# A change to a kernel

A Trainium2 kernel in raw Bass. Each change is traced through the code before it is run; then its result is given, and at the end why.

## The inputs

From the reference program:

~~~python
D_MODEL = 1024
BATCH = 1
SEQ = 128
DEPTH = 2
DEC_BATCH = 1
DEC_SEQ = 1024
PAST_LEN = 128
GRID_W = 64
N_MIXERS = 2
EXPAND = 2
D_INNER = EXPAND * D_MODEL
N_HEADS = 8
HEAD_DIM = D_INNER // (2 * N_HEADS)
V_DIM = 2 * HEAD_DIM
AXIS_DIM = HEAD_DIM // 2
ROPE_BASE = 10000.0
N_FOURIER_GROUPS = 8
FOURIER_GROUP_DIM = D_INNER // N_FOURIER_GROUPS
N_FOURIER_LAYERS = (DEPTH + 1) // 2
N_ATTN_LAYERS = DEPTH // 2
Q_BLOCK = 128
EPS = 1e-6
LAMBDA_STD = 0.1
kernel_name = 'hybrid_fnet_diffattn_dit_step'
_drawn_inputs = setup_inputs
def setup_inputs(seed: int = 0) -> dict:
    key = jax.random.key(seed)
    ks = jax.random.split(key, 19)
    nrm = jax.random.normal
    f32 = jnp.float32
    return {
        'x_prompt': nrm(ks[0], (BATCH, SEQ, D_MODEL), f32),
        'x_sample': nrm(ks[1], (DEC_BATCH, DEC_SEQ, D_MODEL), f32),
        'cache_k': nrm(ks[2], (DEC_BATCH, N_ATTN_LAYERS, PAST_LEN, N_HEADS, 2 * HEAD_DIM), f32),
        'cache_v': nrm(ks[3], (DEC_BATCH, N_ATTN_LAYERS, PAST_LEN, N_HEADS, V_DIM), f32),
        'c': nrm(ks[4], (DEC_BATCH, D_MODEL), f32),
        'c_ctx': nrm(ks[5], (D_MODEL,), f32),
        'norm_g': 1.0 + 0.01 * nrm(ks[6], (DEPTH, D_MODEL), f32),
        'w_ada': 0.5 * D_MODEL ** -0.5 * nrm(ks[7], (DEPTH, D_MODEL, 3 * D_MODEL), f32),
        'b_ada': 0.01 * nrm(ks[8], (DEPTH, 3 * D_MODEL), f32),
        'w_in_fourier': D_MODEL ** -0.5 * nrm(ks[9], (N_FOURIER_LAYERS, D_MODEL, 2 * D_INNER), f32),
        'w_out_fourier': D_INNER ** -0.5 * nrm(ks[10], (N_FOURIER_LAYERS, D_INNER, D_MODEL), f32),
        'w_in_attn': D_MODEL ** -0.5 * nrm(ks[11], (N_ATTN_LAYERS, D_MODEL, 4 * D_INNER), f32),
        'w_out_attn': D_INNER ** -0.5 * nrm(ks[12], (N_ATTN_LAYERS, D_INNER, D_MODEL), f32),
        'lam_q1': LAMBDA_STD * nrm(ks[13], (N_ATTN_LAYERS, HEAD_DIM), f32),
        'lam_k1': LAMBDA_STD * nrm(ks[14], (N_ATTN_LAYERS, HEAD_DIM), f32),
        'lam_q2': LAMBDA_STD * nrm(ks[15], (N_ATTN_LAYERS, HEAD_DIM), f32),
        'lam_k2': LAMBDA_STD * nrm(ks[16], (N_ATTN_LAYERS, HEAD_DIM), f32),
        'subln_g': 1.0 + 0.01 * nrm(ks[17], (N_ATTN_LAYERS, V_DIM), f32),
        'final_norm_g': 1.0 + 0.01 * nrm(ks[18], (D_MODEL,), f32),
    }
def setup_inputs(seed=0):
    import zlib
    import numpy as np
    out = dict(_drawn_inputs(seed))
    spreads = {}
    factors = {'cache_k': 7.531,
     'cache_v': 6.55,
     'norm_g': 5.907,
     'b_ada': 4.032,
     'lam_q1': 64.0,
     'lam_k1': 64.0,
     'lam_q2': 7.231,
     'lam_k2': 7.907,
     'subln_g': 63.831,
     'final_norm_g': 32.638}
    for name, (base, spread) in spreads.items():
        noise = np.random.default_rng([zlib.crc32(name.encode()), seed]).standard_normal(out[name].shape)
        drawn = base * np.exp(spread * noise) if base else spread * noise
        out[name] = __import__('jax').numpy.asarray(drawn.astype(out[name].dtype))
    for name, factor in factors.items():
        out[name] = (out[name] * factor).astype(out[name].dtype)
    return out
~~~

## The kernel

This version passes the check below. Parts that the changes do not touch are left out, as marked.

~~~python
import math
from contextlib import ExitStack
import numpy as np
import concourse.bass as bass
from concourse import mybir
F32 = mybir.dt.float32
F32R = mybir.dt.float32r
ALU = mybir.AluOpType
ACT = mybir.ActivationFunctionType
AX = mybir.AxisListType
P = 128
D = 1024
DT = D // P
NS = 1024
NP = 128
T = NS + NP
CH = 384
NCH = T // CH
TT = T // P
H = 8
E = 2048
ET = E // P
UC = 256
# ... lines 24 to 26 left out
QUAD = 4 * P
HIGH = 168448
SLOTS = 578
# ... lines 30 to 35 left out
BANK = 512
def split3(ap):
    return ap.rearrange("p (a b) -> p a b", a=NCH)
def passes(w_hi, w_lo, x_hi, x_lo):
    return ((w_hi, x_hi), (w_hi, x_lo), (w_lo, x_hi))
# ... lines 41 to 44 left out
    def close_stage(self, nc):
        for semaphore in self.semaphores:
            nc.gpsimd.sem_clear(semaphore)
        for semaphore in self.cleared:
            nc.release_semaphore(semaphore)
        self.semaphores, self.cleared = [], self.semaphores
class InverseRms:
    def __init__(self, sh, sem, ps, name, first, stop, sum_bank, banks):
        self.sh, self.ps, self.first, self.stop, self.sum_bank, self.banks = sh, ps, first, stop, sum_bank, banks
        self.summed, self.rooted, self.inverted, self.spread, self.done = (
            sem(f"{name}_rms_{n}") for n in ("summed", "rooted", "inverted", "spread", "done"))
# ... lines 56 to 82 left out
    def __init__(self, nc, sh, q_d, k_d, past_k, v_d, past_v, g_d, y_d):
        self.q_d, self.k_d, self.past_k, self.g_d, self.y_d = q_d, k_d, past_k, g_d, y_d
        self.v_d, self.past_v = v_d, past_v
        self.q, self.k, at = [], [], sh.base
        for s in range(2):
            for what, size, into in (("q", NS, self.q), ("k", KEYS, self.k)):
                pair = []
                for part in ("hi", "lo"):
                    pair.append(nc.alloc_sbuf_tensor_at(f"a_{what}{s}_{part}", [P, 2, size], F32R, offset=at))
                    at += 4 * 2 * size
                into.append(pair)
        self.end = at
        self.arrived = [[nc.alloc_semaphore(f"a_qk_in{s}{half}") for half in range(2)] for s in range(2)]
        self.v = [[nc.alloc_sbuf_tensor_at(f"a_v{s}_{part}", [P, TT, UC], F32R, offset=sh.base + at + 4 * TT * UC * p)
                   for p, part in enumerate(("hi", "lo"))] for s, at in enumerate((125952, 88064))]
        self.v_arrived = [nc.alloc_semaphore(f"a_v_in{s}") for s in range(2)]
    def load(self, eng, n, s, half):
        arrived = self.arrived[s][half]
        for part in range(2):
            q, k = self.q[s][part][:, half, :].bitcast(F32), self.k[s][part][:, half, :].bitcast(F32)
            eng.dma_start(q, self.q_d[part][n, half][:, 0:NS]).then_inc(arrived, 16)
            eng.dma_start(k[:, 0:NS], self.k_d[part][n, half][:, 0:NS]).then_inc(arrived, 16)
            eng.dma_start(k[:, NS:KEYS], self.past_k[part][n, half]).then_inc(arrived, 16)
# ... lines 106 to 110 left out
class ProjectTiles:
    def __init__(self, nc, sh, w_src):
        def tile(name, shape, offset, dt=F32R):
            return nc.alloc_sbuf_tensor_at(f"p1_{name}", shape, dt, offset=sh.base + offset)
        self.w_src = w_src
        self.x = tile("x", [P, DT, 2 * CH], 49152, F32)
        self.x_late = tile("x_late", [P, DT, CH], 155648, F32)
        self.late_lo = tile("late_lo", [P, DT, CH], 155648)
        self.late_hi = tile("late_hi", [P, DT, CH], 167936)
        at = {(0, 1): (73728, 79872), (0, 0): (86016, 104448), (1, 0): (92160, 110592), (1, 1): (98304, 116736)}
        self.quarter = {key: tuple(tile(f"h{key[0]}{key[1]}_{part}", [P, DT // 2, CH], offset)
                                   for part, offset in zip(("hi", "lo"), offsets)) for key, offsets in at.items()}
        self.w_raw = tile("w_raw", [P, 2, DT * UC], 122880, F32)
        self.w = [[tile(f"w{s}_{part}", [P, DT, UC], offset + 8192 * k) for k, part in enumerate(("hi", "lo"))]
                  for s, offset in enumerate((139264, 49152))]
        self.x_in = [nc.alloc_semaphore(f"p1_x_in{c}") for c in range(NCH)]
        self.t_done, self.h_hi_done, self.h_lo_done = (nc.alloc_semaphore(f"p1_{n}") for n in ("t_done", "h_hi_done", "h_lo_done"))
        self.t_summed = nc.alloc_semaphore("p1_t_summed")
        self.raw_in = [nc.alloc_semaphore(f"p1_raw_in{s}") for s in range(2)]
        self.w_hi_done, self.w_lo_done = (nc.alloc_semaphore(f"p1_{n}") for n in ("w_hi_done", "w_lo_done"))
# ... lines 131 to 142 left out
    def load_w(self, eng, n):
        eng.dma_start(self.w_raw[:, n % 2, :], self.w_src[n]).then_inc(self.raw_in[n % 2], 16)
# ... lines 145 to 155 left out
class OutTiles:
    NR = 4
    AHEAD_D, LATE_D = (slice(0, 5), slice(7, 8)), slice(5, 7)
    def __init__(self, nc, sh, layer):
        def tile(name, shape, offset):
            return nc.alloc_sbuf_tensor_at(f"o{layer}_{name}", shape, F32, offset=sh.base + offset)
        self.y_raw = tile("y_raw", [P, self.NR, CH], 180224)
        self.w_raw = tile("w_raw", [P, 2, D], 186368)
        early = tile("x_early", [P, 6, CH], 194560)
        late = tile("x_late", [P, 2, CH], 186368)
        self.x = [early[:, d, :] for d in range(6)] + [late[:, d, :] for d in range(2)]
        self.sq = tile("sq", [P, CH], 203776)
        self.y_in = [nc.alloc_semaphore(f"o{layer}_y_in{s}") for s in range(self.NR)]
        self.w_in = [nc.alloc_semaphore(f"o{layer}_w_in{s}") for s in range(2)]
        self.x_out = [nc.alloc_semaphore(f"o{layer}_x_out{d}") for d in range(DT)]
    def begin(self, nc, sh, layer):
# ... lines 172 to 176 left out
        self.w_hi_done, self.w_lo_done, self.y_hi_done, self.y_lo_done = (
            nc.alloc_semaphore(f"o{layer}_{n}") for n in ("w_hi_done", "w_lo_done", "y_hi_done", "y_lo_done"))
# ... lines 179 to 182 left out
    def w_hi(self, act, e, ds=slice(0, DT)):
        act.wait_ge(self.w_in[e % 2], 16 * (e // 2 + 1))
        act.copy(self.w[:, ds, 0, e, :], self.raw(e, ds)).then_inc(self.w_hi_done, 1)
    def w_lo(self, dve, e, ds=slice(0, DT)):
# ... lines 187 to 198 left out
    def first_y_hi(self, act, e):
        act.wait_ge(self.y_in[e % self.NR], 16)
        act.copy(self.y_hi[:, e, :], self.y_raw[:, e % self.NR, :]).then_inc(self.y_hi_done, 1)
# ... lines 202 to 205 left out
    def load_y(self, eng, y_src, k, c, e):
        eng.dma_start(self.y_raw[:, k % self.NR, :], y_src[e][:, c * CH:(c + 1) * CH]).then_inc(self.y_in[k % self.NR], 16)
    def load_w(self, eng, w_src, e):
        eng.dma_start(self.w_raw[:, e % 2, :], w_src[e]).then_inc(self.w_in[e % 2], 16)
    def load(self, eng, y_src, w_src):
        for e in range(self.NR):
            self.load_y(eng, y_src, e, 0, e)
            if e < 2:
                self.load_w(eng, w_src, e)
XW = 1156
class FoldTiles:
# ... lines 217 to 222 stand in the diff
        d, odd = k % DT, k // DT
        return self.x[:, d, SLOTS * odd:SLOTS * (odd + 1)]
    def load_w(self, eng, w_u, j, q, d):
        eng.dma_start(self.w_raw[:, j % 3].rearrange("p a b -> p (a b)"), w_u[q, d]).then_inc(self.raw_in[j % 3], 16)
def modulated_gate(nc, sh, fold, x_in, cond, w_ada, b_ada, norm_g, lam_in, subln, final_g, ident, w_src, g_d, w_u):
    with ExitStack() as ctx:
        def at(name, shape, offset, dt=F32):
            return nc.alloc_sbuf_tensor_at(f"g_{name}", shape, dt, offset=sh.base + offset)
        def sem(name):
            return sh.own(nc.alloc_semaphore(f"g_{name}"))
# ... lines 233 to 236 left out
        rows = at("rows", [4, 2 * D], 74752)
        cond4 = at("cond4", [P, DT, 4], 148704, F32R)
        h_hi = at("h_hi", [P, DT, T + 2], 0, F32R)
        wada = at("wada", [P, 3, D], 36928)
        h_lo = at("h_lo", [P, DT, T + 2], 53408, F32R)
        w_raw = at("w_raw", [P, 2, DT * UC], 90336)
        w_hi = at("w_hi", [P, 2, DT, UC], 106720, F32R)
        w_lo = at("w_lo", [P, 2, DT, UC], 123104, F32R)
        stage = at("stage", [P, 2, T], 139488)
        sums = at("sums", [P, 8 * DT], 148704)
        cnd = at("cond", [P, DT, 2], 148960)
        lam4, lam2, elam = at("lam4", [P, 4], 149024), at("lam2", [P, 2], 149056), at("elam", [P, 2], 149088)
        x = fold.x
        first = at("first", [P, 2, 514], 49280)
        rest = at("rest", [P, 2, SLOTS - 512], 149120)
        lift = at("lift", [P, 2, 2], 149664)
        weighed = at("weighed", [P, 2, 2 * D], 189376)
        NQ = 2 * D // BANK
        ps = ctx.enter_context(nc.psum_tensor("g_ps", [P, 8, BANK], F32))
        TURNED, LAM, SUMS, SPREAD = 4, 5, 3, (7, 3, 7)
        cond_in, small_in = sem("cond_in"), sem("small_in")
        wada0_in = [sem(f"wada0_in{k}") for k in range(DT)]
        x_tile_in = [sem(f"x_in{k}") for k in range(DT)]
        silu_done = sem("silu_done")
# ... lines 261 to 266 stand in the diff
        scaled = [sem(f"scaled{s}") for s in range(2)]
        mod_turned = sem("mod_turned")
        mod_biased = sem("mod_biased")
# ... lines 270 to 274 left out
        rms_summed, rms_rooted, rms_inverted, rms_spread, rms_done = (
            sem(f"rms_{n}") for n in ("summed", "rooted", "inverted", "spread", "done"))
# ... lines 277 to 281 left out
        raw_in = [sem(f"raw_in{s}") for s in range(2)]
        hi_ready = [sem(f"hi_ready{s}") for s in range(2)]
        lo_ready = [sem(f"lo_ready{s}") for s in range(2)]
        proj_done = sem("proj_done")
# ... lines 286 to 290 left out
        summed = sem("summed")
        biased = sem("biased")
        modulated = sem("modulated")
# ... lines 294 to 301 left out
        SUM_UNITS = (3, 6)
        PER = DT
        GROUPS = len(SUM_UNITS) * PER
# ... lines 305 to 314 left out
        def _(sp):
# ... lines 316 to 320 left out
            for k in range(1, DT):
                sp.dma_start(wada0[:, k, :], w_ada[0, k][:, 0:2 * D]).then_inc(wada0_in[k], 16)
            sp.dma_start(w_raw[:, 0, :], w_src[0]).then_inc(raw_in[0], 16)
            for k in range(DT):
                sp.dma_start(x[:, k, 0:T], x_in[k]).then_inc(x_tile_in[k], 16)
            sp.dma_start(w_raw[:, 1, :], w_src[1]).then_inc(raw_in[1], 16)
            def load_wada(r):
                p, row, half = wada_part(r)
                layer, third = (1, half) if p == 0 else (1 - half, 2)
                sp.dma_start(wada[:, r % 3, :], w_ada[layer, row][:, third * D:(third + 1) * D]).then_inc(wada_in[r % 3], 16)
# ... lines 331 to 333 left out
            for n in range(H):
                if n + 2 < H:
                    sp.wait_ge(lo_ready[n % 2], n // 2 + 1)
                    sp.dma_start(w_raw[:, n % 2, :], w_src[n + 2]).then_inc(raw_in[n % 2], 16)
                for b, ranges in enumerate((ROWS0, ROWS1)):
                    for r in ranges[n]:
# ... lines 340 to 348 stand in the diff
        @block.tensor
        def _(pe):
            pe.wait_ge(ones_set, 2)
            pe.wait_ge(cond_split, 1)
            for k in range(DT):
                for q in range(NQ):
                    if q % 2 == 0:
                        pe.wait_ge(row_hi, 2 * k + q // 2 + 1)
                    pe.matmul(ps[0:4, q, :], cond4[:, k, :], wada0_hi[k % 2][:, q * BANK:(q + 1) * BANK],
                              start=(k == 0), stop=False, skip_group_check=True)
                for q in range(NQ):
                    if q % 2 == 0:
                        pe.wait_ge(row_lo, 2 * k + q // 2 + 1)
# ... lines 362 to 373 left out
            def square_sums():
                pe.wait_ge(ss_step, DT)
                for t in range(TT):
                    mm = pe.matmul(ps[:, SUMS, t:t + 1], sh.ss[:, t * P:(t + 1) * P], sh.ones[:, 0:1],
                                   start=(t == 0), stop=True, skip_group_check=True)
                mm.then_inc(rms_summed, 1)
# ... lines 380 to 405 left out
            def first_products(b, d):
                pe.wait_ge(*((first_lo, 1) if d < 4 else (lo_ready[0], 1)))
                pe.wait_ge(h_lo_done, d + 1)
                for j, (a, xv) in enumerate(operands(0, b, d)):
                    for c in range(NCH):
                        mm = product(0, b, d, j, c, a, xv)
                if d == DT - 1:
                    mm.then_inc(proj_done, 1)
# ... lines 414 to 426 stand in the diff
                s = n % 2
                pe.wait_ge(lo_ready[s], n // 2 + 1)
                for b in range(2):
                    pe.wait_ge(scaled[b], n)
                    for d in range(DT):
                        for j, (a, xv) in enumerate(operands(s, b, d)):
                            for c in range(NCH):
                                mm = product(n, b, d, j, c, a, xv)
                        if d == DT - 1:
# ... lines 436 to 441 stand in the diff
            act.activation(sh.cond[:], cnd[:], ACT.Silu).then_inc(silu_done, 1)
            def square(k):
# ... lines 444 to 448 left out
            act.copy(cond4[:, :, 0:2], sh.cond[:, :, :]).then_inc(cond_hi_done, 1)
            for k in range(DT):
# ... lines 451 to 453 left out
                for half in range(2):
                    cols = slice(half * D, (half + 1) * D)
                    act.copy(wada0_hi[k % 2][:, cols], wada0[:, k, cols]).then_inc(row_hi, 1)
# ... lines 457 to 459 left out
            def split_hi(n):
                act.wait_ge(raw_in[n % 2], 16 * (n // 2) + 16)
# ... lines 462 to 470 left out
            for d in range(DT):
# ... lines 472 to 475 left out
                if d == 0:
                    act.copy(h_hi[:, :, T:T + 2], sh.mod[:, 0, 0:DT, :]).then_inc(shift_split, 1)
# ... lines 478 to 481 left out
            act.activation(sh.rms[:, :], ps[:, SUMS, 0:TT], ACT.Sqrt, bias=sh.eps[:, 0:1],
                           scale=1.0 / D).then_inc(rms_rooted, 1)
            for c in range(NCH):
                act.wait_ge(rms_spread, c + 1)
                act.copy(sh.ss[:, c * CH:(c + 1) * CH], ps[:, SPREAD[c], 0:CH]).then_inc(rms_done, 1)
            for n in range(H):
                if 1 <= n < H - 1:
                    split_hi(n + 1)
                for d in NORMS[n - 1] if n > 0 else ():
                    act.wait_ge(t_done, d + 1)
                    for tok, m in PIECES:
# ... lines 493 to 498 stand in the diff
                    op.then_inc(drained[b], 1)
        @block.vector
        def _(dve):
            dve.wait_ge(small_in, 16 * 6)
            dve.tensor_tensor(lam2[:, :], lam4[:, 0:4:2], lam4[:, 1:4:2], ALU.mult).then_inc(lam_prod, 1)
            dve.tensor_scalar(sh.subln[:, :], sh.subln[:, :], 1.0 - LAM_INIT, None, ALU.mult).then_inc(subln_done, 1)
            def add_square(k):
# ... lines 506 to 508 left out
                else:
                    dve.wait_ge(ss_step, k)
                    dve.tensor_tensor(sh.ss[:, :], sh.ss[:, :], sq[:, k % 2, :], ALU.add).then_inc(ss_step, 1)
# ... lines 512 to 517 left out
            dve.tensor_tensor(cond4[:, :, 2:4], sh.cond[:, :, :], cond4[:, :, 0:2].bitcast(F32), ALU.subtract).then_inc(cond_split, 1)
# ... lines 519 to 558 left out
            def scale(n, b):
# ... lines 560 to 592 left out
            def settle():
                dve.wait_ge(fold_step, steps[0])
            def fold_tile(d):
# ... lines 596 to 606 left out
                settle()
                step(dve.tensor_copy(first[:, 1, 256:257], first[:, 1, 128:129]))
                step(dve.tensor_copy(rest[:, 0, 0:1], first[:, 0, 128:129]))
                settle()
                for odd, (sign, other) in enumerate(signs):
                    two = fold.rows(DT * odd + d)
                    up = first[:, odd, :].rearrange("p (a b) -> p a b", b=257)[:, :, 0:P]
                    down = first[:, odd, 1:513].rearrange("p (a b) -> p a b", b=256)[:, :, 255:127:-1]
# ... lines 615 to 620 stand in the diff
                weigh(r)
            dve.wait_ge(rms_rooted, 1)
            dve.reciprocal(sh.rms[:, :], sh.rms[:, :]).then_inc(rms_inverted, 1)
            dve.wait_ge(lam_exp, 1)
            dve.scalar_tensor_tensor(sh.neg_lam[:, :], elam[:, 1:2], -LAM_INIT, elam[:, 0:1],
                                     ALU.add, ALU.subtract).then_inc(lam_done, 1)
# ... lines 627 to 633 left out
            for n in range(1, H):
                if n in SUM_UNITS:
                    for k in range(PER):
                        add_up(PER * SUM_UNITS.index(n) + k)
# ... lines 638 to 640 left out
                    for d in NORMS[n]:
                        norm(d)
                for r in ROWS0[n]:
# ... lines 644 to 667 stand in the diff
            pool.memset(sh.eps[:, :], EPS).then_inc(ones_set, 1)
def project(nc, sh, tiles, x_src, x_stored, rope, out, kept_d, past, ahead, heads):
    LAYER = 1
# ... lines 671 to 674 left out
    def made(n, event):
        return 1 + int(event == "late1") if n == 0 else 2 + len(EVENTS) * (n - 1) + EVENTS.index(event) + 1
# ... lines 677 to 680 left out
    def summed(n, event):
# ... lines 682 to 688 left out
    with ExitStack() as ctx:
        def at(name, shape, offset, dt=F32):
            return nc.alloc_sbuf_tensor_at(f"p1_{name}", shape, dt, offset=sh.base + offset)
        def sem(name):
            return sh.own(nc.alloc_semaphore(f"p1_{name}"))
# ... lines 694 to 719 left out
        ps = ctx.enter_context(nc.psum_tensor("p1_ps", [P, 8, BANK], F32))
# ... lines 721 to 733 left out
        raw_in = [sh.own(semaphore) for semaphore in tiles.raw_in]
        w_hi_done, w_lo_done = sh.own(tiles.w_hi_done), sh.own(tiles.w_lo_done)
# ... lines 736 to 740 left out
        proj_done = sem("proj_done")
# ... lines 742 to 748 left out
        lit, scaled = sem("lit"), sem("scaled")
# ... lines 750 to 756 left out
            sem(f"own_{n}") for n in ("hi", "lo", "multiplied", "squared", "logged", "rooted", "factor", "scaled",
                                      "back", "gated"))
# ... lines 759 to 1222 left out
                    dve.tensor_scalar(x, x, out["scale"][:, b:b + 1], None, ALU.mult).then_inc(scaled, 1)
# ... lines 1224 to 1321 left out
def fourier_mix(nc, sh, fold, w_u, w_ny, g_d, y_d, dft_tok, dft_chan, ahead):
    with ExitStack() as ctx:
# ... lines 1324 to 1328 left out
        def own(name, shape, dt=F32):
            offset = (free[0] + 31) // 32 * 32
            free[0] = offset + size(shape)
            return at(name, shape, dt, offset), offset
        def sem(name):
            return sh.own(nc.alloc_semaphore(f"f_{name}"))
        TILE5 = 5
        REST = SLOTS - 4 * P
        hp_hi, hp_at = own("hp_hi", [P, DT, SLOTS], F32R)
        hp_lo, _ = own("hp_lo", [P, DT, SLOTS], F32R)
        free[0] += size([P, 3, 2, QUAD])
        w_raw = fold.w_raw
        w_sum, _ = own("w_sum", [P, 2, QUAD])
        w_hi, _ = own("w_hi", [P, 3, QUAD], F32R)
        w_lo, _ = own("w_lo", [P, 3, QUAD], F32R)
        free[0] += 8768
        hm_hi, hm_at = own("hm_hi", [P, DT, SLOTS], F32R)
        hm_lo, _ = own("hm_lo", [P, DT, SLOTS], F32R)
        u_hi, u_lo, u_at = [], [], []
        for q in range(2):
            for name, into in (("u_hi", u_hi), ("u_lo", u_lo)):
                tile, offset = own(f"{name}{q}", [P, 2, TILE5, QUAD], F32R)
# ... lines 1351 to 1359 left out
        def aliased(name, shape, dt=F32):
            offset = (late[0] + 31) // 32 * 32
# ... lines 1362 to 1372 left out
        an_hi = aliased("an_hi", [P, SPEC], F32R)
        an_lo = aliased("an_lo", [P, SPEC], F32R)
        late[0] = sh.base + 30720
        y = aliased("y", [P, 2, 2, T])
        g = aliased("g", [P, 3, 2, T])
        ps = ctx.enter_context(nc.psum_tensor("f_ps", [P, 8, BANK], F32))
        raw_in = [sh.own(semaphore) for semaphore in fold.raw_in]
        ny_in = sem("ny_in")
        tok_in, chan_in = sem("tok_in"), sem("chan_in")
        zeroed = sem("zeroed")
        gate_step = sem("gate_step")
        fold_hi = sem("fold_hi")
        fold_lo = sem("fold_lo")
        w_summed = sem("w_summed")
        w_hi_done = sem("w_hi_done")
        w_lo_done = sem("w_lo_done")
        chunk_done = sem("chunk_done")
# ... lines 1390 to 1407 left out
        sh.heads_stored = [(semaphore, 16 * H // 2) for semaphore in y_out]
        for semaphore in fold.stored:
            sh.own(semaphore)
        BLOCKS = [(0, 0), (0, 1), (1, 1), (1, 0)]
        CHUNKS = len(BLOCKS) * DT
# ... lines 1413 to 1415 left out
        def token_tile(t):
            return slice(t * P, min((t + 1) * P, SLOTS))
        def rows(t):
            return P if t < 4 else REST
# ... lines 1420 to 1422 left out
        for name, width in (("e0", EVEN), ("e1", EVEN), ("e4", 324), ("e2", 256), ("e3", 256),
                            ("o0", EVEN), ("o1", EVEN), ("o4", 66), ("o2", 256), ("o3", 256)):
# ... lines 1425 to 1436 stand in the diff
        count = 0
        for n in UNITS:
# ... lines 1439 to 1442 left out
        def spectrum_at(part):
            return (slice(0, 324), slice(324, SPEC))[part]
        def width(what, part):
            return 324 if part == 0 else 256
        @block.sync
# ... lines 1448 to 1457 stand in the diff
                    sp.dma_start(tok_raw[:, :], dft_tok).then_inc(tok_in, 16)
                    sp.dma_start(chan_raw[:, :], dft_chan).then_inc(chan_in, 16)
# ... lines 1460 to 1464 left out
            for semaphore in fold.stored:
# ... lines 1466 to 1472 left out
            for n in range(H):
# ... lines 1474 to 1481 left out
                sp.dma_start(y_d[n], y[:, s]).then_inc(y_out[s], 16)
                if n + 3 < H:
# ... lines 1484 to 1504 stand in the diff
                    mm.then_inc(chunk_done, 1)
            pe.wait_ge(ny_split, 2)
            pe.wait_ge(bank_lo, BANKS - 8 + 3)
            for d in range(DT):
                for p, (a, x) in enumerate(passes(ny_hi[:, d, :], ny_lo[:, d, :], hp_hi[:, d, :], hp_lo[:, d, :])):
# ... lines 1510 to 1520 left out
            def tokens(n):
                q, at_col = n // 4, (n % 4) * P
                for k, (what, part) in enumerate(pieces(n)):
# ... lines 1524 to 1528 left out
                    for m, name in enumerate(order):
                        t = int(name[1])
                        if n == H:
                            hi, lo = (x[0:rows(t), t, :] for x in (un_hi, un_lo))
                        else:
                            hi, lo = (x[q][0:rows(t), what == "B", t, at_col:at_col + P] for x in (u_hi, u_lo))
# ... lines 1535 to 1540 left out
            def spectra(n):
# ... lines 1542 to 1551 left out
                for near in range(2):
                    bank = 3 + 2 * s + near
                    for m in range(2):
                        for p, (a, tile) in enumerate(passes(chan_hi[:, near + 2 * m, :], chan_lo[:, near + 2 * m, :], ab_hi, ab_lo)):
                            for half, x in enumerate(moving(tile, m, near)):
                                pe.matmul(ps[:, bank, 256 * half:256 * half + 256], a, x,
                                          start=(m == 0 and p == 0 and half == 0), stop=(m == 1 and p == 2),
                                          skip_group_check=True)
# ... lines 1560 to 1577 left out
        def _(pool):
            pool.memset(un_hi[:].bitcast(F32), 0.0).then_inc(zeroed, 1)
            pool.memset(un_lo[:].bitcast(F32), 0.0).then_inc(zeroed, 1)
# ... lines 1581 to 1588 stand in the diff
                h_hi = (hp_hi, hm_hi)[k // DT]
                act.copy(h_hi[:, k % DT, :], fold.rows(k)).then_inc(fold_hi, 1)
            def drain(bank):
                b, t = bank // TILE5, bank % TILE5
# ... lines 1593 to 1602 stand in the diff
                rows_hi(DT + d)
                weights_hi(DT + d + 1)
                if d == 0:
                    for semaphore in fold.stored:
# ... lines 1607 to 1609 left out
            for j in range(2 * DT, CHUNKS):
                if j + 1 < CHUNKS:
# ... lines 1612 to 1616 left out
            act.copy(tok_hi[:, :], tok_raw[:, :]).then_inc(const_hi, 1)
            act.wait_ge(chan_in, 16)
            act.copy(chan_hi[:].rearrange("p a b -> p (a b)"), chan_raw[:, :]).then_inc(const_hi, 1)
# ... lines 1620 to 1630 left out
            def spectrum_hi(n):
                for k, (what, part) in enumerate(pieces(n)):
# ... lines 1633 to 1640 left out
                    act.copy(into, ps[0:held, piece % 3, 0:wide]).then_inc(spec_hi, 1)
# ... lines 1642 to 1646 left out
        def _(dve):
            done = [0]
            def step(op):
                done[0] += 1
                op.then_inc(gate_step, 1)
            def settle():
# ... lines 1653 to 1670 stand in the diff
                b, t = bank // TILE5, bank % TILE5
                q, odd = BLOCKS[b]
# ... lines 1673 to 1682 stand in the diff
                              ny_hi[:].rearrange("p d g -> p (d g)").bitcast(F32), ALU.subtract).then_inc(ny_split, 1)
            for d in range(DT):
                weights_sum(DT + d + 1)
                weights_lo(DT + d)
                rows_lo(DT + d)
# ... lines 1688 to 1690 left out
            for j in range(2 * DT, CHUNKS):
# ... lines 1692 to 1710 left out
            def spectrum_lo(n, k):
# ... lines 1712 to 1715 left out
                if n == H:
                    into, hi, held = an_lo[0:H, span], an_hi[0:H, span], H
                else:
                    held = P - (what == "B")
                    into, hi = (x[0:held, n % 2, int(what == "B"), span] for x in (ab_lo, ab_hi))
# ... lines 1721 to 1768 left out
def out_project(nc, sh, layer, y_src, w_src, x_src, x_dst, tiles, stored, y_out=None, following=None):
    with ExitStack() as ctx:
        def at(name, shape, offset, dt=F32):
            return nc.alloc_sbuf_tensor_at(f"o{layer}_{name}", shape, dt, offset=sh.base + offset)
        def sem(name):
            return sh.own(nc.alloc_semaphore(f"o{layer}_{name}"))
# ... lines 1775 to 1777 left out
        AHEAD = (0, 2)[layer]
# ... lines 1779 to 1783 left out
        w_raw, y_raw, x, sq, NR = tiles.w_raw, tiles.y_raw, tiles.x, tiles.sq, tiles.NR
        ps = ctx.enter_context(nc.psum_tensor(f"o{layer}_ps", [P, 8, BANK], F32))
# ... lines 1786 to 1792 left out
        w_hi_done, w_lo_done, y_hi_done, y_lo_done = (
            sh.own(semaphore) for semaphore in (tiles.w_hi_done, tiles.w_lo_done, tiles.y_hi_done, tiles.y_lo_done))
# ... lines 1795 to 1800 left out
        early_rms = InverseRms(sh, sem, ps, "early", 0, 2 * NCH, 6, (5, 7))
# ... lines 1802 to 2072 left out
def attention(nc, sh, keys_in, g_d, y_d, ahead, following):
    with ExitStack() as ctx:
        def sb(name, shape, dt=F32):
            return ctx.enter_context(nc.sbuf_tensor(f"a_{name}", shape, dt))
        def sem(name):
            return sh.own(nc.alloc_semaphore(f"a_{name}"))
        q, k, v = keys_in.q, keys_in.k, keys_in.v
        def at(name, shape, offset, dt=F32):
# ... lines 2081 to 2089 left out
        ps = ctx.enter_context(nc.psum_tensor("a_ps", [P, 8, BANK], F32))
# ... lines 2091 to 2116 left out
        GROUPS = [(0, 1, 2, 3), (4, 5, 6, 7), (8,)]
# ... lines 2118 to 2384 left out
def build(nc, a):
    with ExitStack() as ctx:
        sh = Shared()
        sh.semaphores, sh.cleared = [], []
        def sb(name, shape):
            return ctx.enter_context(nc.sbuf_tensor(name, shape, F32))
        sh.ones = sb("ones", [P, P])
        sh.cond = sb("cond_silu", [P, DT, 2])
        sh.bias = sb("ada_bias", [P, 2, 3 * DT, 2])
        sh.norm_g = sb("norm_g_cols", [P, 2, DT, 2])
        sh.ident = sb("ident", [P, P])
        sh.rms = sb("rms", [P, TT])
        sh.eps = sb("eps", [P, 1])
        sh.mod = sb("mod", [P, 2, 3 * DT, 2])
        sh.ss = sb("ss", [P, T])
        sh.neg_lam = sb("neg_lam", [P, 1])
        sh.subln = sb("subln_col", [P, 2])
        sh.final_g = sb("final_g_col", [P, DT])
        sh.base = (nc.sbuf_base + 31) // 32 * 32
        def tiles(x):
            return x.rearrange("(n b) p t -> n p b t", b=2)
        fold = FoldTiles(nc, sh)
        modulated_gate(nc, sh, fold, a["xT"], a["cond"], a["w_ada"], a["b_ada"], a["norm_g"], a["lam"], a["subln"], a["final_g"],
                       a["ident"], a["w_in0"], a["g0"], a["w_u"])
        sh.close_stage(nc)
        mixed_y = OutTiles(nc, sh, 0)
        fourier_mix(nc, sh, fold, a["w_u"], a["w_ny"], tiles(a["g0"]), tiles(a["y0"]), a["dft_tok"], a["dft_chan"],
                    lambda eng: mixed_y.load(eng, a["y0"], a["w_out0"]))
        sh.close_stage(nc)
        projected = ProjectTiles(nc, sh, a["w_in1"])
        out_project(nc, sh, 0, a["y0"], a["w_out0"], a["xT"], a["x1"], mixed_y, sh.heads_stored, following=projected)
        sh.close_stage(nc)
        halves = "n c b r t -> n c (b r) t"
        by_part = lambda what, view, **sizes: [a[f"{what}_{part}"].rearrange(view, **sizes) for part in ("hi", "lo")]
# ... lines 2419 to 2421 left out
        def first_head(eng):
            for half in range(2):
                keys_in.load(eng, 0, 0, half)
# ... lines 2425 to 2448 left out
def tables():
# ... lines 2450 to 2461 left out
    even, odd = 2 * np.arange(NS // 4 + 1), 2 * np.arange(NS // 4) + 1
# ... lines 2463 to 2511 left out
    mirror, rows = mirror_order(), rows_of_half()
# ... lines 2513 to 2554 left out
~~~

## The check

Each version is built for the chip and then run in the instruction-level simulator with its race detector on. The run must end, and the outputs must be finite and agree with the reference within bounds. A version can fail by a data race, a semaphore race, a deadlock, NaN or inf, wrong values, a read of memory that it has not written, or a refusal by the build. The simulator fills memory that was never written with NaN and refuses most reads of bytes that still belong to an earlier tile.

## Change 1, to the kernel above

~~~diff
--- before.py
+++ after.py
@@ -217,6 +217,10 @@
     def __init__(self, nc, sh):
         self.x = nc.alloc_sbuf_tensor_at("f_x", [P, DT, XW], F32, offset=sh.base + 152384)
         self.w_raw = nc.alloc_sbuf_tensor_at("f_w_raw", [P, 3, 2, QUAD], F32, offset=sh.base + 36992)
+        early = lambda name, width, offset, dt: nc.alloc_sbuf_tensor_at(f"f_early_{name}", [P, 2, width], dt, offset=sh.base + offset)
+        self.early_sum = early("sum", QUAD, 90432, F32)
+        self.early_hi, self.early_lo = early("hi", QUAD, 94528, F32R), early("lo", QUAD, 98624, F32R)
+        self.early_row_hi, self.early_row_lo = early("row_hi", SLOTS, 102720, F32R), early("row_lo", SLOTS, 107360, F32R)
         self.stored = [nc.alloc_semaphore(f"p0_stored{s}") for s in range(2)]
         self.raw_in = [nc.alloc_semaphore(f"f_raw_in{s}") for s in range(3)]
     def rows(self, k):
@@ -261,6 +265,7 @@
         cond_hi_done, cond_split = sem("cond_hi_done"), sem("cond_split")
         row_hi, row_lo, row_used = sem("row_hi"), sem("row_lo"), sem("row_used")
         first_lo = sem("first_lo")
+        early_summed, early_hi_done, early_lo_done = sem("early_summed"), sem("early_hi_done"), sem("early_lo_done")
         mod_mm = sem("mod_mm")
         row_out = [sem(f"row_out{k}") for k in range(2)]
         shift_split = sem("shift_split")
@@ -340,9 +345,13 @@
                         if r + 3 < 4 * DT:
                             sp.wait_ge(weighed_done, r + 1)
                             load_wada(r + 3)
-                    if n == H - 1 and b == 1:
+                    if n == H - 1 and b == 0:
                         sp.wait_ge(weighed_done, 4 * DT)
                         for j in range(3):
+                            fold.load_w(sp, w_u, j, 0, j)
+                    if n == H - 1 and b == 1:
+                        sp.wait_ge(early_summed, 2)
+                        for j in range(3, 5):
                             fold.load_w(sp, w_u, j, 0, j)
                     sp.wait_ge(drained[b], n + 1)
                     sp.dma_start(g_d[2 * n + b], stage[:, b, :]).then_inc(stored[b], 16)
@@ -414,13 +423,12 @@
             for d in range(DT - 2):
                 for b in range(2):
                     first_products(b, d)
-                if d == 4:
-                    square_sums()
+            square_sums()
+            first_products(0, DT - 2)
             spread(0)
             spread(1)
-            first_products(0, DT - 2)
+            first_products(0, DT - 1)
             spread(2)
-            first_products(0, DT - 1)
             first_products(1, DT - 2)
             first_products(1, DT - 1)
             for n in range(1, H):
@@ -436,6 +444,17 @@
                             mm.then_inc(proj_done, 1)
                         if n in SUM_UNITS and b == 0:
                             turn_sums(PER * SUM_UNITS.index(n) + d)
+            pe.wait_ge(early_lo_done, 2)
+            pe.wait_ge(scaled[0], H)
+            pe.wait_ge(summed, GROUPS)
+            for t in range(5):
+                if t == 4:
+                    pe.wait_ge(scaled[1], H)
+                slots = slice(t * P, min((t + 1) * P, SLOTS))
+                for p, (a, xv) in enumerate(passes(fold.early_row_hi[:, 0, slots], fold.early_row_lo[:, 0, slots],
+                                                   fold.early_hi[:, 0, :], fold.early_lo[:, 0, :])):
+                    pe.matmul(ps[0:slots.stop - slots.start, t, :], a, xv, start=(p == 0), stop=False,
+                              skip_group_check=True)
         @block.scalar
         def _(act):
             act.wait_ge(cond_in, 16)
@@ -493,6 +512,12 @@
                         op = act.activation(x[:, d, tok], x[:, d, tok], ACT.Identity, bias=sh.mod[:, 0, d, m:m + 1])
                     op.then_inc(shifted, 1)
                 for b in range(2):
+                    if n == H - 1 and b == 1:
+                        act.wait_ge(proj_done, 2 * (H - 1))
+                        for j in range(2):
+                            act.wait_ge(early_summed, j + 1)
+                            act.copy(fold.early_hi[:, j, :], fold.early_sum[:, j, :]).then_inc(early_hi_done, 1)
+                            act.copy(fold.early_row_hi[:, j, :], fold.rows(j)).then_inc(early_hi_done, 1)
                     act.wait_ge(scaled[b], n + 1)
                     for tok, m in PIECES:
                         op = act.activation(stage[:, b, tok], stage[:, b, tok], ACT.Silu, bias=lift[:, b, m:m + 1])
@@ -615,6 +640,26 @@
                     step(dve.tensor_tensor(two[:, 0:256].rearrange("p (a b) -> p a b", b=P), up, down, sign))
                     step(dve.tensor_tensor(two[:, 256:512].rearrange("p (a b) -> p a b", b=P), up, down, other))
                     step(dve.tensor_copy(two[:, 512:578], rest[:, odd, :]))
+            def modulate():
+                dve.wait_ge(summed, GROUPS)
+                by_tile = sums[:, :].rearrange("p (j c) -> p j c", c=2)
+                dve.tensor_tensor(sh.mod[:, 1], by_tile[:, 0:3 * DT], sh.bias[:, 1], ALU.add).then_inc(biased, 1)
+                dve.tensor_tensor(sh.mod[:, 0, 2 * DT:3 * DT], by_tile[:, 3 * DT:4 * DT],
+                                  sh.bias[:, 0, 2 * DT:3 * DT], ALU.add).then_inc(modulated, 1)
+                dve.wait_ge(biased, 1)
+                scale = sh.mod[:, 1, DT:2 * DT]
+                dve.scalar_tensor_tensor(scale, scale, 1.0, sh.norm_g[:, 1], ALU.add, ALU.mult).then_inc(modulated, 1)
+            def early_sum(j):
+                dve.wait_ge(fold.raw_in[j], 16)
+                dve.wait_ge(proj_done, 2 * (H - 1))
+                dve.tensor_tensor(fold.early_sum[:, j, :], fold.w_raw[:, j, 0, :], fold.w_raw[:, j, 1, :],
+                                  ALU.add).then_inc(early_summed, 1)
+            def early_low(j):
+                dve.wait_ge(early_hi_done, 2 * j + 2)
+                settle()
+                dve.tensor_tensor(fold.early_lo[:, j, :], fold.early_sum[:, j, :], fold.early_hi[:, j, :].bitcast(F32), ALU.subtract)
+                dve.tensor_tensor(fold.early_row_lo[:, j, :], fold.rows(j), fold.early_row_hi[:, j, :].bitcast(F32),
+                                  ALU.subtract).then_inc(early_lo_done, 1)
             split_lo(1)
             dve.wait_ge(ss_step, DT)
             for r in ROWS0[0][:2]:
@@ -644,24 +689,24 @@
                     weigh(r)
                 if n == 1:
                     split_lo(2)
+                if n == H - 1:
+                    modulate()
                 for d in FOLDS0[n]:
                     fold_tile(d)
                 scale(n, 0)
+                if n == H - 1:
+                    for j in range(2):
+                        early_sum(j)
                 if 1 < n < H - 1:
                     split_lo(n + 1)
                 for r in ROWS1[n]:
                     weigh(r)
                 for d in FOLDS1[n]:
                     fold_tile(d)
+                    if d == 6:
+                        for j in range(2):
+                            early_low(j)
                 scale(n, 1)
-            dve.wait_ge(summed, GROUPS)
-            by_tile = sums[:, :].rearrange("p (j c) -> p j c", c=2)
-            dve.tensor_tensor(sh.mod[:, 1], by_tile[:, 0:3 * DT], sh.bias[:, 1], ALU.add).then_inc(biased, 1)
-            dve.tensor_tensor(sh.mod[:, 0, 2 * DT:3 * DT], by_tile[:, 3 * DT:4 * DT],
-                              sh.bias[:, 0, 2 * DT:3 * DT], ALU.add).then_inc(modulated, 1)
-            dve.wait_ge(biased, 1)
-            scale = sh.mod[:, 1, DT:2 * DT]
-            dve.scalar_tensor_tensor(scale, scale, 1.0, sh.norm_g[:, 1], ALU.add, ALU.mult).then_inc(modulated, 1)
         @block.gpsimd
         def _(pool):
             pool.memset(sh.ones[:, :], 1.0).then_inc(ones_set, 1)
@@ -1425,12 +1470,13 @@
             cols[name] = slice(start, start + width)
             start += width
         block = ctx.enter_context(nc.Block())
+        ROWS = [*range(2, DT), 0, 1, *range(DT, 2 * DT)]
         def wait_chunk(eng, j):
             b, d = j // DT, j % DT
             if d == DT - 1:
                 eng.wait_ge(bank_done, TILE5 * (b + 1))
             else:
-                eng.wait_ge(chunk_done, (DT - 1) * b + d + 1)
+                eng.wait_ge(chunk_done, (DT - 1) * b + d)
         PIECES = [("A", 0), ("A", 1), ("B", 0), ("B", 1)]
         UNITS = [0, H] + list(range(1, H))
         first_piece = {}
@@ -1448,10 +1494,10 @@
         def _(sp):
             def load_w(j):
                 q = BLOCKS[j // DT][0]
-                sp.wait_ge(w_summed, j - 2)
+                sp.wait_ge(w_summed, j - 4)
                 fold.load_w(sp, w_u, j, q, j % DT)
             sp.dma_start(ny_raw[:, :], w_ny).then_inc(ny_in, 16)
-            for j in range(3, CHUNKS):
+            for j in range(5, CHUNKS):
                 load_w(j)
                 if j == 3 * DT + 2:
                     sp.wait_ge(bank_done, TILE5 * 3)
@@ -1484,21 +1530,25 @@
                     sp.dma_start(g[:, n % 3], g_d[n + 3]).then_inc(g_in[n % 3], 16)
         @block.tensor
         def _(pe):
-            for j in range(CHUNKS):
+            for j in range(1, CHUNKS):
                 b, d = j // DT, j % DT
                 q, odd = BLOCKS[b]
-                h_hi, h_lo = ((hp_hi, hp_lo), (hm_hi, hm_lo))[odd]
-                pe.wait_ge(w_lo_done, j + 1)
-                if b < 2:
-                    pe.wait_ge(fold_lo, j + 1)
+                h_hi, h_lo = (x[:, d, :] for x in ((hp_hi, hp_lo), (hm_hi, hm_lo))[odd])
+                if j == 1:
+                    h_hi, h_lo = fold.early_row_hi[:, 1, :], fold.early_row_lo[:, 1, :]
+                    u_w = fold.early_hi[:, 1, :], fold.early_lo[:, 1, :]
+                else:
+                    pe.wait_ge(w_lo_done, j - 1)
+                    u_w = w_hi[:, j % 3, :], w_lo[:, j % 3, :]
+                    if b < 2:
+                        pe.wait_ge(fold_lo, j - 1 if b == 0 else j + 1)
                 for t in range(TILE5):
                     bank = TILE5 * b + t
                     if d == 0 and bank >= 8:
                         pe.wait_ge(bank_lo, bank - 8 + 1)
-                    for p, (a, x) in enumerate(passes(h_hi[:, d, token_tile(t)], h_lo[:, d, token_tile(t)],
-                                                      w_hi[:, j % 3, :], w_lo[:, j % 3, :])):
+                    for p, (a, x) in enumerate(passes(h_hi[:, token_tile(t)], h_lo[:, token_tile(t)], *u_w)):
                         mm = pe.matmul(ps[0:rows(t), bank % 8, :], a, x, start=(d == 0 and p == 0),
-                                       stop=(d == DT - 1 and p == 2))
+                                       stop=(d == DT - 1 and p == 2), skip_group_check=(b == 0))
                     if d == DT - 1:
                         mm.then_inc(bank_done, 1)
                 if d < DT - 1:
@@ -1581,8 +1631,8 @@
         @block.scalar
         def _(act):
             def weights_hi(j):
-                act.wait_ge(w_summed, j + 1)
-                if j >= 3:
+                act.wait_ge(w_summed, j - 1)
+                if j >= 5:
                     wait_chunk(act, j - 3)
                 act.copy(w_hi[:, j % 3, :], w_sum[:, j % 2, :]).then_inc(w_hi_done, 1)
             def rows_hi(k):
@@ -1593,10 +1643,12 @@
                 q, odd = BLOCKS[b]
                 act.wait_ge(bank_done, bank + 1)
                 act.copy(u_hi[q][0:rows(t), odd, t, :], ps[0:rows(t), bank % 8, :]).then_inc(bank_hi, 1)
-            weights_hi(0)
-            for d in range(DT):
+            weights_hi(2)
+            for d in range(2, DT):
                 rows_hi(d)
                 weights_hi(d + 1)
+            for d in range(2):
+                rows_hi(d)
             act.wait_ge(ny_in, 16)
             act.copy(ny_hi[:].rearrange("p d g -> p (d g)"), ny_raw[:, :]).then_inc(ny_split, 1)
             for d in range(DT):
@@ -1653,18 +1705,18 @@
                 dve.wait_ge(gate_step, done[0])
             def weights_sum(j):
                 dve.wait_ge(raw_in[j % 3], 16 * (j // 3) + 16)
-                if j >= 2:
-                    dve.wait_ge(w_lo_done, j - 1)
+                if j >= 4:
+                    dve.wait_ge(w_lo_done, j - 3)
                 odd = BLOCKS[j // DT][1]
                 dve.tensor_tensor(w_sum[:, j % 2, :], w_raw[:, j % 3, 0, :], w_raw[:, j % 3, 1, :],
                                   ALU.subtract if odd else ALU.add).then_inc(w_summed, 1)
             def weights_lo(j):
-                dve.wait_ge(w_hi_done, j + 1)
+                dve.wait_ge(w_hi_done, j - 1)
                 dve.tensor_tensor(w_lo[:, j % 3, :], w_sum[:, j % 2, :], w_hi[:, j % 3, :].bitcast(F32),
                                   ALU.subtract).then_inc(w_lo_done, 1)
             def rows_lo(k):
                 h_hi, h_lo = ((hp_hi, hp_lo), (hm_hi, hm_lo))[k // DT]
-                dve.wait_ge(fold_hi, k + 1)
+                dve.wait_ge(fold_hi, ROWS.index(k) + 1)
                 dve.tensor_tensor(h_lo[:, k % DT, :], fold.rows(k), h_hi[:, k % DT, :].bitcast(F32),
                                   ALU.subtract).then_inc(fold_lo, 1)
             def drain(bank):
@@ -1673,10 +1725,12 @@
                 dve.wait_ge(bank_hi, bank + 1)
                 dve.tensor_tensor(u_lo[q][0:rows(t), odd, t, :], ps[0:rows(t), bank % 8, :],
                                   u_hi[q][0:rows(t), odd, t, :].bitcast(F32), ALU.subtract).then_inc(bank_lo, 1)
-            weights_sum(0)
-            for d in range(DT):
+            weights_sum(2)
+            for d in range(2, DT):
                 weights_sum(d + 1)
                 weights_lo(d)
+                rows_lo(d)
+            for d in range(2):
                 rows_lo(d)
             dve.wait_ge(ny_split, 1)
             dve.tensor_tensor(ny_lo[:].rearrange("p d g -> p (d g)"), ny_raw[:, :],
~~~

### Trace

1. Hunks in order.
- FoldTiles: five SBUF tiles `early_sum`, `early_hi`, `early_lo`, `early_row_hi`, `early_row_lo` at offsets 90432 to 107360.
- Three semaphores: `early_summed`, `early_hi_done`, `early_lo_done`.
- Gate SP: `fold.load_w` for j=0..2 moves to (n=7, b=0); new loads j=3,4 at (n=7, b=1) after `early_summed` 2.
- Gate PE: `square_sums`, `spread`, `first_products` reordered.
- Gate PE tail: chunk 0 of the Fourier stage into `g_ps` banks 0..4, `stop=False`.
- Gate ACT: four copies into `early_hi`, `early_row_hi` at (n=7, b=1).
- Gate DVE: `modulate`, `early_sum`, `early_low` defined; `modulate` moves ahead of `scale(7, 0)`.
- Fourier: `ROWS`, `wait_chunk` one lower, SP loads from j=5, PE from j=1, ACT and DVE chains from 2, counts lower by 2.

2. Bytes of the new tiles. [P,2,512] is 4096 B; [P,2,578] is 4624 B. `early_sum` 90432–94528, `early_hi` –98624, `early_lo` –102720, `early_row_hi` 102720–107344, `early_row_lo` 107360–111984. Gate `w_raw` covers 90336–106720 (slot 0 to 98528, slot 1 above); gate `w_hi` covers 106720–123104, slot 0 to 114912. So the early tiles lie over both `w_raw` slots and `w_hi` slot 0.

3. Is `w_hi` slot 0 free? Head 6 uses s=0, head 7 s=1. `proj_done` rises twice per head, so `wait_ge(proj_done, 2 * (H - 1))` = 14 means head 6 is complete. ACT has that wait before `early_row_hi`; `early_low` follows through `early_hi_done`. `early_sum` waits for 14 too. `w_raw` slot 1 last holds head 7's weights, read by `split_hi(7)` at ACT n=6 and `split_lo(7)` at DVE n=6; ACT's `act.wait_ge(early_summed, j + 1)` comes from a DVE instruction after `split_lo(7)` and after `scale(7, 0)`, whose body is left out. No printed line reads these bytes as `w_raw` again.

4. Fourier layout. `hp_hi` and `hp_lo` take 18496 B each, to 36992; the skip of 12288 gives 49280; `w_sum` to 53376, `w_hi` to 59520, `w_lo` to 65664; +8768 gives 74432; `hm_hi`, `hm_lo` end at 111424, if `free[0]` starts at `sh.base` (left out; 36992 agrees with `fold.w_raw`). `hm_hi` spans 74432–92928, `hm_lo` 92928–111424, `u_hi0` starts at 111424. All three overlap early tiles, which PE reads at j=1.

5. Are those writes after chunk 1? `hm_hi` is first written by `rows_hi(DT)` on ACT, behind `weights_hi(5)`, which waits `wait_chunk(act, 2)` = `chunk_done` 2; chunk 1 gives the first increment. `hm_lo` is written by `rows_lo(8)` after `fold_hi` ≥ `ROWS.index(8) + 1` = 9, hence later still. `u_hi0` is written by `drain` after `bank_done`, at d=7. All three follow chunk 1.

6. Moved loads into `fold.w_raw` (36992–49280), over gate `wada` (36928–49216) and 64 B beyond. `weighed_done` 32 is awaited before them; the ROWS0 loop with its waits comes first on SP. Whether all 32 rows are weighed before `scale(7, 0)` depends on ROWS1[7], left out. If some lay later, SP would only issue later, and DVE's `early_sum` would then wait on `raw_in` ahead of `weigh`: a deadlock, not decidable from printed lines.

7. `fold.raw_in` counts. Loads 0,1,2 give 16 each. Loads 3,4 reuse slots 0,1 after `early_summed` 2, so their readers are complete and `wait_ge(fold.raw_in[j], 16)` has passed. `fold.raw_in` is owned only in `fourier_mix`, so it survives the stage close. `weights_sum(2)` wants 16 on slot 2; j=3,4 want 32; j=5 wants 32 on slot 2, loaded after `w_summed` ≥ 1, the sum of j=2. For j=31: `w_summed` ≥ 27 is sum 28, same slot. Loads 3,4 have no waiter in the gate block, as loads 0..2 had none before; their readers wait on their own semaphores.

8. Fourier counts. Sum j gives `w_summed` j−1; `weights_hi(j)` waits j−1; `weights_lo(j)` waits `w_hi_done` j−1; PE waits `w_lo_done` j−1. `weights_sum(4)` waits `w_lo_done` 1 (lo of 2, same `w_sum` slot). Chunk (b,d), d<7, gives `chunk_done` 7b+d: (0,1)→1, (0,6)→6, (1,0)→7, (3,6)→27. `fold_lo`: rows 2..7 give 1..6 (j−1), rows 0,1 give 7,8, row 8 gives 9 (j+1). `weights_hi(8)` waits chunk 5. `weights_sum(8)` waits lo(6), issued earlier. No cycle appears. Lines 1466–1472, 1607–1609, 1612–1616, 1688–1690 and 1692–1710 are left out.

9. PSUM use in the tail. Banks 0–2 and 4–6 or 0–5 serve `product`, whose bank map is left out. `scaled[0]` ≥ 8 precedes t=0, `scaled[1]` ≥ 8 precedes t=4, `summed` ≥ 16 covers `turn_sums`. With SUMS=3, SPREAD using 3 and 7, and the shift column, the placement of the wait at t=4 fits b=0 in 0–2 and b=1 from bank 4. Each bank gets `start=(p == 0)`; t=4 writes 66 rows, equal to `REST`. `g_ps` and `f_ps` both take all 8 banks, so bank t is the same memory. The Trainium skill, "PSUM — Partial Sum Buffer", states that written-bits belong to physical PSUM and that a matmul without the first flag adds where they are set. Chunks 1..7 thus add onto chunk 0, and no start falls in banks 0–4 between. The first read is under `f_ps`, after PE has written it under that name.

10. Completion of the tail. The last tail matmul carries no increment. The same page says matmuls start and complete in program order, so chunk 1 follows on PE; `bank_done` then covers both.

11. `early_low`. The `early_lo` subtract has no increment; the next DVE instruction has. PE reads both after `early_lo_done` 2. The page named above gives VectorE's queue as strict FIFO; the two writes touch different tiles, and the count sits on the later one. `early_sum` is read after `early_hi_done`, which follows `early_summed`.

12. ACT reads `fold.rows(j)`: x tiles 0,1, written by DVE `fold_tile`. ACT's link is `early_summed`, raised by a later DVE instruction. If tiles 0,1 are folded by FOLDS0[7] the order holds; those tables are left out, as is the head at which d==6 falls. A head before 7 would deadlock `early_low`.

13. `modulate` writes `sh.mod[:, 1]` and `sh.mod[:, 0, 16:24]`; the printed ACT reads use `sh.mod[:, 0, 0:8]`. `summed` 16 comes from unit 6 through `add_up`, before n=7.

14. PE reorder: `spread(0)` now follows `square_sums` by one `first_products`; it needs ACT's Sqrt, placed after the d loop. `first_products(0, 6)` needs `h_lo_done` 7; `first_products(0, 7)` was already after `spread(1)`. The Sqrt merely comes later; the DVE lines 519–558 are left out.

15. The printed lines show no fault. The riskiest new access is chunk 1's read of early tiles under `hm_hi`/`hm_lo`, closed by `wait_chunk(act, j - 3)` at j=5; next is the accumulation across two PSUM tensors and the unseen fold tables. The version is expected to pass.

Verdict before the run: it passes the check (chance of passing: 62 in 100).

### Result

The version read memory that it had not written, or went out of bounds.

~~~text
RuntimeError: Attempt to read data for psum tensor f_ps (id: 2) accessed memory that's potentially conflicting with
  - g_ps (line 259, 
~~~

## Trying a fix

The message says that a read through `f_ps` (id 2) met bytes conflicting with `g_ps`, allocated at line 259; its text is cut after that. The gate's new tail writes chunk 0 into `g_ps` banks 0 to 4 with `stop=False`. `fourier_mix` then takes the same eight banks as `f_ps`, and `for j in range(1, CHUNKS)` starts at d=1, so `start=(d == 0 and p == 0)` is false. Chunk 1's first matmul in each bank must therefore read the old sum in order to add, and those bytes still belong to `g_ps`. Step 9 noticed the shared banks but wrongly placed a write before the first read. One repair keeps one tensor over both stages. Restoring `start=True` would lose chunk 0, so both stages get `fold.ps`, released before `out_project` allocates its banks.

~~~diff
--- before.py
+++ after.py
@@ -257,5 +257,5 @@
         weighed = at("weighed", [P, 2, 2 * D], 189376)
         NQ = 2 * D // BANK
-        ps = ctx.enter_context(nc.psum_tensor("g_ps", [P, 8, BANK], F32))
+        ps = fold.ps
         TURNED, LAM, SUMS, SPREAD = 4, 5, 3, (7, 3, 7)
         cond_in, small_in = sem("cond_in"), sem("small_in")
@@ -1421,5 +1421,5 @@
         y = aliased("y", [P, 2, 2, T])
         g = aliased("g", [P, 3, 2, T])
-        ps = ctx.enter_context(nc.psum_tensor("f_ps", [P, 8, BANK], F32))
+        ps = fold.ps
         raw_in = [sh.own(semaphore) for semaphore in fold.raw_in]
         ny_in = sem("ny_in")
@@ -2459,4 +2459,6 @@
             return x.rearrange("(n b) p t -> n p b t", b=2)
         fold = FoldTiles(nc, sh)
+        front = ExitStack()
+        fold.ps = front.enter_context(nc.psum_tensor("gf_ps", [P, 8, BANK], F32))
         modulated_gate(nc, sh, fold, a["xT"], a["cond"], a["w_ada"], a["b_ada"], a["norm_g"], a["lam"], a["subln"], a["final_g"],
                        a["ident"], a["w_in0"], a["g0"], a["w_u"])
@@ -2465,4 +2467,5 @@
         fourier_mix(nc, sh, fold, a["w_u"], a["w_ny"], tiles(a["g0"]), tiles(a["y0"]), a["dft_tok"], a["dft_chan"],
                     lambda eng: mixed_y.load(eng, a["y0"], a["w_out0"]))
+        front.close()
         sh.close_stage(nc)
         projected = ProjectTiles(nc, sh, a["w_in1"])
~~~

Chunk 0 and chunks 1 to 7 now name one tensor, so the accumulating read finds bytes of its own tensor, with their written-bits set. The total stays at eight banks, and `front.close()` returns them before `o0_ps` is allocated. New risks are group state carried over from the gate's `stop=False` matmuls into checked Fourier matmuls, and a fault in the later Fourier counts that this one hid. The counts agree in the printed lines, so passing is likelier than not. Chance of passing: 77 in 100.

The patched version passed the check.

The run confirms that one allocation over both stages satisfies the check, and that no later fault stops the version; it was not run on a chip. The patch only quiets the check: banks, instructions and order stay as before, and the sum's owner is made explicit. It gives up nothing of the change. The group state that the forecast feared raised no refusal. The printed lines show no other sum that crosses two stages.

## Why change 1 failed

The deciding rule comes from the check: most reads of bytes that still belong to an earlier tile are refused under a new name, and this accumulating read was one of them. Before the change, j=0 opened each of these banks with `start` true under `f_ps`, so no old contents were needed.

The Trainium skill, "PSUM — Partial Sum Buffer", gives the chip's rule: written-bits belong to physical PSUM, and aliasing tensors share them. By that page the partial sum would carry over on the chip even under two names; only the simulator's refusal was observed.

The trace in hindsight. Step 9 reached the place and closed it wrongly: "The first read is under `f_ps`, after PE has written it under that name." It counted a matmul with `start` false only as a write. The same step had already said "Chunks 1..7 thus add onto chunk 0", and adding needs the old contents. The two separate `psum_tensor` lines, the printed `start=(d == 0 and p == 0)` and the check's stated refusal were enough to decide the case. The step applied the chip's rule and skipped the checker's.

Step 15 ranked the accumulation across two tensors as a second risk without reopening it. Its sentence "The printed lines show no fault" is false, since the deciding lines were all printed. The deadlocks that steps 6 and 12 left open on the unseen tables did not occur in the patched version.

Step 4 overstates one overlap: `hm_hi` (74432–92928) covers only part of `early_sum`, which PE does not read. The byte and semaphore counts of steps 2, 7 and 8 recount correctly.

To carry over. When a change starts a PSUM accumulation in one stage and continues it in another, treat the first matmul with `start` false as a read of the bank. For this check, see that both stages use the same `psum_tensor` allocation, not two names over the same banks.
